# A change to a kernel

A Trainium2 kernel in raw Bass. Each change is traced through the code before it is run; then its result is given, and at the end why.

## The inputs

From the reference program:

~~~python
D_MODEL = 1024
BATCH = 1
SEQ = 128
DEPTH = 2
DEC_BATCH = 1
DEC_SEQ = 1024
PAST_LEN = 128
GRID_W = 64
N_EVEN = (DEPTH + 1) // 2
N_ODD = DEPTH // 2
A_WIDTH = D_MODEL // 2
A_HEADS = 4
A_HEAD_DIM = A_WIDTH // A_HEADS
F_MIN = 1e-30
B_WIDTH = D_MODEL - A_WIDTH
HYENA_ORDER = 2
FILTER_EMB = 33
FILTER_HID = 64
SHORT_CONV = 3
DECAY_TARGET = 1e-2
FAST_DECAY = 0.3
SLOW_DECAY = 1.5
C_HEADS = 4
C_HEAD_DIM = D_MODEL // C_HEADS
ROPE_BASE = 10000.0
N_EXPERTS = 16
EXPERT_FF = 1408
CAP_FACTOR = 2
CHUNK = 64
LN_EPS = 1e-5
DN_ALPHA = (2 * DEPTH) ** 0.25
DN_BETA = (8 * DEPTH) ** -0.25
EVEN_IN = 5 * A_WIDTH + 3 * B_WIDTH
ODD_IN = 4 * D_MODEL
F32 = jnp.float32
kernel_name = 'hgrn2_hyena_retention_ecmoe_diffusion_step'
~~~

The reference program's inputs, by name, type and shape:

~~~text
x_prompt: float32 [1, 128, 1024]
x_sample: float32 [1, 1024, 1024]
state_hgrn: float32 [1, 1, 2, 4, 128, 128]
state_ret: float32 [1, 1, 2, 4, 256, 256]
c: float32 [1, 1024]
c_ctx: float32 [1024]
ada_w: float32 [2, 1024, 6144]
ada_b: float32 [2, 6144]
ln_g: float32 [2, 2, 1024]
ln_b: float32 [2, 2, 1024]
even_w_in: float32 [1, 1024, 4096]
even_w_out: float32 [1, 1024, 1024]
hgrn_lb: float32 [1, 2, 512]
hgrn_norm_w: float32 [1, 512]
hyena_conv_w: float32 [1, 3, 1536]
hyena_conv_b: float32 [1, 1536]
hyena_w1: float32 [1, 33, 64]
hyena_b1: float32 [1, 64]
hyena_w2: float32 [1, 64, 64]
hyena_b2: float32 [1, 64]
hyena_w3: float32 [1, 64, 2048]
hyena_freq: float32 [1, 2, 64]
hyena_bias: float32 [1, 2, 512]
odd_w_in: float32 [1, 1024, 4096]
odd_w_out: float32 [1, 1024, 1024]
ret_decay: float32 [1, 2, 4]
moe_router: float32 [2, 1024, 16]
moe_w1: float32 [2, 16, 1024, 1408]
moe_w3: float32 [2, 16, 1024, 1408]
moe_w2: float32 [2, 16, 1408, 1024]
~~~

## The kernel

This version passes the check below. Parts that the changes do not touch are left out, as marked.

~~~python
import math
from contextlib import ExitStack
import numpy as np
import concourse.bass as bass
from concourse import mybir
F32 = mybir.dt.float32
U32 = mybir.dt.uint32
BF16 = mybir.dt.bfloat16
ALU = mybir.AluOpType
ACT = mybir.ActivationFunctionType
AX = mybir.AxisListType
P = 128
D = 1024
KD = D // P
L_LAT, L_CTX = 1024, 128
# ... lines 16 to 117 left out
def build(nc, I, O):
    ctx = ExitStack()
    with ctx:
# ... lines 121 to 129 left out
        def next_block():
            taken.clear()
            return sem("stage_done"), sem("dve_seq"), sem("act_seq")
        WORDS = 53100
        arena = ctx.enter_context(nc.sbuf_tensor("arena", [P, WORDS], F32))
# ... lines 135 to 141 left out
        def at(off, *dims, parts=P):
            n = int(np.prod(dims))
# ... lines 144 to 162 left out
        stage_done, dve_seq, act_seq = next_block()
        n_stage = {}
        def stage_end(eng, name):
# ... lines 166 to 172 left out
        class Modulation:
# ... lines 174 to 230 left out
            def pe_columns(s, pe):
                pe.wait_ge(s.evac, 6)
                for i, kind in enumerate((0, 1, 3, 4)):
# ... lines 234 to 237 left out
            def columns(s, dve, ch):
# ... lines 239 to 246 left out
                dve.engine_nop().then_inc(s.colt, 1)
        class ModulationBeside(Modulation):
# ... lines 249 to 309 left out
                b, _ = s.buffer(m)
                if m > s.EARLY:
                    sp.wait_ge(s.half, 4 * (m - s.EARLY))
                elif m >= 2:
                    sp.wait_ge(s.used, m - 1 if m < s.EARLY else m)
                sp.dma_start(s.W[b], I["ada_w"][s.l, kh * 512:(kh + 1) * 512, q * D:(q + 1) * D]
                             .rearrange("(k p) n -> p k n", p=P)).then_inc(s.wl[b], 16)
            def rows_half(s, pe, m):
                q, kh = divmod(m, 2)
                b, count = s.buffer(m)
                if m == 0:
                    pe.wait_ge(s.cond, 1)
                pe.wait_ge(s.wl[b], 16 * count)
                for k in range(4):
                    for j in range(4):
                        i = pe.matmul(PS[32 * j:32 * j + 32, 7 if q == 1 else 5, 0:256], s.condp[:, 4 * kh + k, :],
                                      s.W[b][:, k, j * 256:(j + 1) * 256], start=kh == 0 and k == 0, stop=kh == 1 and k == 3)
                i.then_inc(s.used, 1)
            def zero_cond(s, dve):
                dve.memset(s.condp, 0.0).then_inc(s.cz, 1)
            def copy_cond(s, act):
                act.wait_ge(s.cz, 1)
                act.copy(s.condp[:, :, 0:2], condT.rearrange("p c k -> p k c")).then_inc(s.cond, 1)
            def add_bias(s, dve, q):
                if q == 0:
                    dve.wait_ge(s.bl, 16)
                dve.wait_ge(s.used, 2 * q + 2 if q < 2 else s.EARLY + q - 1)
                dve.tensor_tensor(s.row[:, q, :], PS[:, 7 if q == 1 else 5, 0:256], s.row[:, q, :], ALU.add).then_inc(s.evac, 1)
            def turn_columns(s, pe, b):
                pe.wait_ge(s.evac, 6)
                if b:
                    pe.wait_ge(s.colt, b)
                for i, kind in enumerate(((0, 1), (3, 4))[b]):
                    for h in range(2):
                        m = pe.transpose(PS[:, 5, (i * 2 + h) * P:(i * 2 + h) * P + P], s.row[:, kind, h * P:h * P + P], ident)
                m.then_inc(s.colf, 1)
            def take_columns(s, dve, ch, b):
                dve.wait_ge(s.colf, b + 1)
                for i in range(2):
                    ps = PS[:, 5, i * 256:i * 256 + 256].rearrange("p (h j w) -> p j h w", h=2, j=4)
                    m = dve.tensor_copy(modc[s.l][:, 2 * b + i, :, :].rearrange("p (j h) c -> p j h c", h=2), ps[:, :, :, 0:2])
                ch.link(m)
                v = modc[s.l][:, 2 * b + 1, :, :].rearrange("p a b -> p (a b)")
                ch.link(dve.tensor_scalar(v, v, 1.0, None, ALU.add))
                dve.engine_nop().then_inc(s.colt, 1)
        U_TURNS = {(12, 1, 1): (0, 1), (13, 0, 1): (2,), (13, 1, 1): (3,), (14, 0, 1): (4,), (14, 1, 1): (5,),
                   (15, 0, 0): (6,), (15, 0, 1): (7,), (15, 1, 0): (8,)}
        U_EVACS = {12: (0, 1, 2), 13: (3, 4), 14: (5, 6)}
        FOLDED, UP_DOWN, TAPS = 512 + L_CTX, (slice(0, 64), slice(64, P)), (0, 1, 2, 3, 4, 6, 5, 7)
        class Front:
            def __init__(s, mod, u, hgrn):
                s.mod, s.u, s.hgrn = mod, u, hgrn
                hgrn.front = s
                o = [24576]
                def take(n):
                    o[0] += n
                    return o[0] - n
                s.spec = at(16384, 4, 2, 8, P)
                s.dec = at(take(4096), 8, 512)
                taps, tapc = [take(4096)], take(1024)
                s.hst = [at(take(1024), 2, 512) for _ in range(2)]
                taps.append(take(4096))
                s.tap = [at(a, 2, 8, 256) for a in taps]
                s.hdn = at(take(FOLDED), FOLDED)
                s.w3 = at(take(2048), 2, 2, 512)
                x, y, z = take(TOK), take(TOK), take(TOK)
                s.z, s.arg, s.rnd = at(x, TOK, parts=33), at(y, FOLDED), at(z, FOLDED)
                s.prod = [at(x + b * 512, 2, 256) for b in range(2)]
                s.prodc = at(x, 2, 512)
                s.even = [at(y + b * 512, 512) for b in range(2)]
                s.even2 = [at(z + b * 512, 512) for b in range(2)]
                s.w1, s.w2 = at(take(64), 64, parts=33), at(take(64), 64)
                s.v4, s.c4 = at(take(64), 64, parts=4), at(take(4), 4)
                s.drow = at(take(1024), 2, 512, parts=1)
                s.specc, s.decc = at(take(256), 2, P), at(take(512), 512)
                hstc = take(1024)
                s.tapc, s.hstc = at(tapc, 2, 512), at(hstc, 2, 512)
                u.x = [at(9216 + t * D, D) for t in range(7)] + [at(tapc, D), at(hstc, D)]
                assert o[0] + 2048 <= FREE, o
                sm = lambda n: sem(f"fr_{n}")
# ... lines 390 to 395 stand in the diff
            def sync(s, sp):
                m = s.mod
                for dst, src in ((ident, I["ident"]), (s.v4[0:1, :], I["hyena_b1"][0:1, :]),
                                 (s.v4[1:2, :], I["hyena_b2"][0:1, :]), (s.v4[2:4, :], I["hyena_freq"][0]),
                                 (s.z, I["z"]), (s.w1, I["hyena_w1"][0]), (s.w2[0:64, :], I["hyena_w2"][0]),
                                 (s.w2[64:P, :], I["hyena_w2"][0])):
                    sp.dma_start(dst, src).then_inc(s.ld, 16)
                m.load_cond(sp)
                for half in UP_DOWN:
                    sp.dma_start(s.w3[half], I["hyena_w3"][0].rearrange("h (o d c) -> h o d c", o=2, d=2)).then_inc(s.w3l, 16)
                for dst, src in ((s.dec, I["decay_lat"]), (s.drow, I["hyena_bias"][0:1]),
                                 (s.decc, I["decay_ctx"]), (s.specc, I["spec_ctx"])):
                    sp.dma_start(dst, src).then_inc(s.dl, 16)
                for kt in (0, 2, 1, 3):
                    if kt == 1:
                        m.load(sp, 0)
                    sp.dma_start(s.spec[:, kt], I["spec_lat"][kt]).then_inc(s.spl[kt], 16)
                m.load_bias(sp)
                m.load(sp, 1)
                m.load(sp, 2)
                n = 0
                for r in range(4):
                    for kt in range(4):
                        if r == 0 and kt in (1, 3):
                            sp.wait_ge(s.se, n + 1)
                            o = kt // 2
                        n += 2 if r == 0 and kt == 0 else (2 if r == 0 else 1)
                        sp.wait_ge(s.se, n)
                        i = 4 * r + kt
                        if kt % 2 and i < 15:
                            s.store(sp, r, kt)
                        if r == 0 and kt in (1, 3):
                            for half in range(2):
                                sp.dma_start(specD[2 * (kt // 2) + half, 8],
                                             s.hstc[:, :, half * 256:half * 256 + 256]).then_inc(s.stc, 16)
                        if i in (1, 3, 5):
                            m.load(sp, 3 + i // 2)
                        if i == 9:
                            sp.wait_ge(m.full, 6)
                            sp.wait_ge(s.stc, 64)
                            s.u.load(sp)
                        if i == 10:
                            m.store(sp)
                        if i == 11:
                            sp.wait_ge(s.te, 32)
                            for j in range(5):
                                s.hgrn.weights(sp, 0, j)
            def store(s, sp, r, kt):
                for t in range(2):
                    sp.dma_start(specD[r, kt // 2 + 2 * t::4][0:2].rearrange("b p c n -> p b (c n)"),
                                 s.hst[t]).then_inc(s.st[t], 16)
            def store_last(s, sp):
                sp.wait_ge(s.se, s.step(3, 3) + 1)
                s.store(sp, 3, 3)
            def wait_stored(s, sp):
                for b in range(2):
                    sp.wait_ge(s.st[b], 16 * 8)
                sp.wait_ge(s.stc, 64)
                sp.wait_ge(s.mod.st, 64)
            def pe_taps(s, pe, r, i):
                n, o, cs = 8 * r + i, r // 2, slice(r % 2 * 256, r % 2 * 256 + 256)
                if n >= 2:
                    pe.wait_ge(s.te, n - 1)
                j, half = TAPS[i], UP_DOWN[i % 2]
                start, step = (j // 2 * 2, 4) if j < 4 else (j % 2 * 256 + 1, 2)
                pe.matmul(PS[:, n % 2, :], s.hdn[half, start:start + 127 * step + 1:step], s.w3[half, o, :, cs],
                          start=True, stop=True).then_inc(s.tf, 1)
            def pe(s, pe):
                m = s.mod
                pe.wait_ge(s.ld, 128)
                for half in UP_DOWN:
                    mm = pe.matmul(PS[half, 6, 0:4], s.v4, ident[0:4, 0:4], start=True, stop=True)
                mm.then_inc(s.full, 1)
                for layer in range(2):
                    if layer:
                        pe.wait_ge(s.hok, 2)
                    for n, w in enumerate((512, 128)):
                        for half in UP_DOWN:
                            if layer:
                                lhs, rhs = s.w2[half, :], s.hdn[half, n * 512:n * 512 + w]
                            else:
                                t0 = L_LAT if n else half.start * 8
                                lhs, rhs = s.w1, s.z[:, t0:t0 + w]
                            mm = pe.matmul(PS[half, 3 * layer + n, 0:w], lhs, rhs, start=True, stop=True)
                    mm.then_inc(s.full, 1)
                    if layer == 0:
                        m.pe_cond(pe)
                pe.wait_ge(s.hok, 3)
                pe.wait_ge(s.w3l, 32)
                for j in range(8):
                    s.pe_taps(pe, 0, j)
                m.rows(pe, 0)
                n = 0
                for r in range(4):
                    tap = s.tap[r % 2]
                    for kt in range(4):
                        if r == 0:
                            o = kt // 2
                            b = 2 + n % 2 * 2
                            if n >= 2:
                                pe.wait_ge(s.se, n - 1)
                            if kt % 2 == 0:
                                for d in range(2):
                                    mm = pe.matmul(PS[:, b + d, :], s.hdn[UP_DOWN[d], 512:FOLDED], s.w3[UP_DOWN[d], o, d, :],
                                                   start=True, stop=True)
                            else:
                                pe.wait_ge(s.se, n - 1)
                                pe.wait_ge(s.dl, 64)
                                for d in range(2):
                                    mm = pe.matmul(PS[:, b + d, :], s.specc[:, d, :], s.tapc[:, d, :], start=True, stop=True)
                            mm.then_inc(s.sf, 1)
                            n += 1
                        if r + 1 < 4:
                            for j in (2 * kt, 2 * kt + 1):
# ... lines 510 to 515 stand in the diff
                            if odd:
                                pe.wait_ge(s.spl[pair + 2], 16)
                        b = 2 + n % 2 * 2
                        if n >= 2:
                            pe.wait_ge(s.se, n - 1)
                        for q in range(2):
                            tile, j0, w = (pair + 2 * q, 4, 4) if odd else (pair, 2 * q, 2)
                            for d in range(2):
                                for j in range(w):
                                    mm = pe.matmul(PS[:, b + q, d * 256:d * 256 + 256], s.spec[:, tile, d, j0 + j, :],
                                                   tap[:, d, j0 + j, :], start=j == 0, stop=j == w - 1)
                                if q == 0 and d == 1 and odd:
                                    mm.then_inc(s.hf, 1)
                                if q == 1 and d == 1:
                                    mm.then_inc(s.sf, 1)
                                for turn in U_TURNS.get((4 * r + kt, q, d), ()):
                                    s.u.turn(pe, turn)
                        n += 1
                        if 4 * r + kt in (1, 3, 5, 7, 9):
                            m.rows(pe, 1 + (4 * r + kt) // 2)
                        if 4 * r + kt == 10:
                            m.pe_columns(pe)
            def act(s, act, ch):
                m = s.mod
                act.wait_ge(s.full, 1)
                act.copy(s.c4, PS[:, 6, 0:4]).then_inc(s.hok, 1)
                m.act_cond(act)
                for layer in range(2):
                    act.wait_ge(s.a1, layer + 1)
                    act.activation(s.hdn, s.arg, ACT.Sin).then_inc(s.hok, 1)
                act.wait_ge(s.hok, 3)
                for q in range(8):
                    n = s.step(q // 2, q % 2 * 2)
                    act.wait_ge(s.sf, n + 1)
                    if q >= 2:
                        act.wait_ge(s.se, s.step((q - 2) // 2, q % 2 * 2 + 1) + 1)
                    act.copy(s.even[q % 2], PS[:, 2 + n % 2 * 2, :]).then_inc(s.ev, 1)
                    if q == 6:
                        for turn in range(0, 5):
                            s.u.evac(act, turn, 0)
                for turn in range(5, 9):
                    s.u.evac(act, turn, 0)
            def step(s, r, kt):
                return 4 * r + 4 + kt if r else 2 * kt + 1
            def dve_taps(s, dve, ch, r, i):
                j = TAPS[i]
# ... lines 562 to 575 stand in the diff
                for layer in range(2):
                    dve.wait_ge(s.hok, layer + 1)
                    dve.wait_ge(s.full, layer + 2)
                    for n, w in enumerate((512, 128)):
                        mm = dve.tensor_scalar(s.arg[:, n * 512:n * 512 + w], PS[:, 3 * layer + n, 0:w],
                                               s.c4[:, layer:layer + 1], s.c4[:, 2 + layer:3 + layer], ALU.add, ALU.mult)
                    ch.link(mm)
                    ch.link(dve.tensor_scalar(s.rnd, s.arg, 1.0 / (2 * math.pi), None, ALU.mult))
                    ch.link(dve.tensor_scalar(s.rnd, s.rnd, BIG, None, ALU.add))
                    ch.link(dve.tensor_scalar(s.rnd, s.rnd, -BIG, None, ALU.add))
                    hi = 6.28125
                    ch.link(dve.scalar_tensor_tensor(s.arg, s.rnd, -hi, s.arg, ALU.mult, ALU.add))
                    ch.link(dve.scalar_tensor_tensor(s.arg, s.rnd, -(2 * math.pi - hi), s.arg, ALU.mult, ALU.add))
                    dve.tensor_scalar(s.arg, s.arg, 3.1415925, -3.1415925, ALU.min, ALU.max).then_inc(s.a1, 1)
                    if layer == 0:
                        dve.wait_ge(s.a1, 1)
                dve.wait_ge(s.dl, 64)
                dve.wait_ge(s.hok, 3)
                for j in range(8):
                    s.dve_taps(dve, ch, 0, j)
                m.add_bias(dve, 0)
                n = 0
                for r in range(4):
                    for kt in range(4):
                        if r == 0:
                            o = kt // 2
                            dve.wait_ge(s.sf, n + 1)
                            ps = PS[:, 2 + n % 2 * 2:4 + n % 2 * 2, :]
# ... lines 604 to 609 stand in the diff
                                dve.tensor_tensor(s.tapc[:, 0, :], p[:, 0, :], p[:, 1, :], ALU.add)
                                ch.link(dve.tensor_tensor(s.tapc[:, 1, :], p[:, 0, :], p[:, 1, :], ALU.subtract))
                            else:
                                if o:
                                    dve.wait_ge(s.stc, 32)
                                ch.link(dve.tensor_copy(s.hstc, ps))
                            dve.engine_nop().then_inc(s.se, 1)
                            n += 1
                        if r + 1 < 4:
                            for j in (2 * kt, 2 * kt + 1):
                                s.dve_taps(dve, ch, r + 1, j)
                        i, q = 4 * r + kt, 2 * r + kt // 2
                        even = (s.even[q % 2], s.even2[q % 2])
                        if kt % 2 == 0:
                            dve.wait_ge(s.sf, n + 1)
                            dve.wait_ge(s.ev, q + 1)
                            second = PS[:, 3 + n % 2 * 2, :]
                            ch.link(dve.tensor_tensor(even[1], even[0], second, ALU.subtract))
                            ch.link(dve.tensor_tensor(even[0], even[0], second, ALU.add))
                        else:
                            for t in range(2):
                                if t == 0:
                                    dve.wait_ge(s.hf, q + 1)
                                else:
                                    dve.wait_ge(s.sf, n + 1)
                                if q:
                                    dve.wait_ge(s.st[t], 16 * q)
                                odd = PS[:, 2 + t + n % 2 * 2, :]
                                dve.tensor_tensor(s.hst[t][:, 0, :], even[t], odd, ALU.add)
                                m_ = dve.tensor_tensor(s.hst[t][:, 1, :], even[t], odd, ALU.subtract)
                                if i == 15 and t == 0:
                                    for turn in range(7, 9):
                                        s.u.evac(dve, turn, 1)
                            ch.link(m_)
                        dve.engine_nop().then_inc(s.se, 1)
                        n += 1
                        if i in (1, 3, 5, 7, 9):
                            m.add_bias(dve, 1 + i // 2)
                        if i == 10:
                            m.columns(dve, ch)
                        for turn in U_EVACS.get(i, ()):
                            s.u.evac(dve, turn, 1)
        def modulate_tile(eng, out, psum, l, kind, k, lat, act):
            g = 0 if lat else 1
            sc, sh = modc[l][:, kind + 1, k, g:g + 1], modc[l][:, kind, k, g:g + 1]
            if act:
                return eng.activation(out, psum, ACT.Identity, bias=sh, scale=sc)
            return eng.tensor_scalar(out, psum, sc, sh, ALU.mult, ALU.add)
        class MixerInput:
            def __init__(s, uT, mod):
                s.uT, s.mod = uT, mod
                s.ld, s.full = sem("u_in"), sem("u_full")
                s.done = [sem("u_evac_act"), sem("u_evac_dve")]
            def load(s, sp):
                for t in (NL, *range(NL)):
                    sp.dma_start(s.x[t], rows_of(t, 0)).then_inc(s.ld, 16)
            def turn(s, pe, n):
                if n == 0:
                    pe.wait_ge(s.ld, 16 * NT)
                elif n == 1:
                    pe.wait_ge(s.mod.colt, 1)
                else:
                    for d in s.done:
                        pe.wait_ge(d, n - 1)
                for i in range(KD):
                    t, k = (i, n - 1) if n else (NL, i)
                    m = pe.transpose(PS[:, n % 2 * 6 + i // 4, i % 4 * P:i % 4 * P + P],
                                     s.x[t][:, k * P:(k + 1) * P], ident)
                m.then_inc(s.full, 1)
            def evac(s, eng, n, half):
                bank = n % 2 * 6 + half
                eng.wait_ge(s.full, n + 1)
                if n == 0:
                    if half == 0:
                        eng.wait_ge(s.mod.colt, 1)
                    for k in range(half * 4, half * 4 + 4):
                        m = modulate_tile(eng, s.uT[:, k, L_LAT:TOK], PS[:, bank, k % 4 * P:k % 4 * P + P], 0, 0, k,
                                          False, half == 0)
                else:
                    m = modulate_tile(eng, s.uT[:, n - 1, half * 512:half * 512 + 512], PS[:, bank, :], 0, 0, n - 1,
# ... lines 690 to 706 left out
        class Hgrn:
# ... lines 708 to 968 left out
            def dve(s, dve, ch):
                s.begin(dve, ch, 0)
                dve.wait_ge(s.cld, 32)
                for h in range(A_H):
# ... lines 973 to 978 left out
                    for l in range(7):
# ... lines 980 to 990 left out
                        if l == 0:
                            dve.engine_nop().then_inc(s.tfree, 1)
# ... lines 993 to 1023 left out
        class HyenaIn:
# ... lines 1025 to 1302 left out
            def pool(s, pool):
                for n in range(4):
                    s.weight_sums(pool, n)
        class HyenaSplit:
# ... lines 1307 to 1350 left out
            def sync(s, sp):
# ... lines 1352 to 1354 left out
                for r in range(1, 4):
                    for n, t in enumerate(s.PAIRS):
# ... lines 1357 to 1369 left out
            def pe_forward(s, pe, r, lo, hi):
                cs = slice(r % 2 * 256, r % 2 * 256 + 256)
                for f in range(lo, hi):
# ... lines 1373 to 1379 left out
                    for q in range(2):
# ... lines 1381 to 1385 left out
                        for a, ts in enumerate(steps):
# ... lines 1387 to 1400 left out
            def pe_inverse(s, pe, r, lo, hi):
                for j in range(lo, hi):
# ... lines 1403 to 1407 left out
                    for q in range(1 if j == 4 else 2):
                        out = PS[:, 6 + n % 2, q * 256:q * 256 + 256]
                        if j < 2:
                            for i, t in enumerate(s.PAIRS):
# ... lines 1412 to 1429 left out
            def pe_out(s, pe, half, ct):
# ... lines 1431 to 1440 left out
                for q in range(2):
                    for i, t in enumerate(s.PAIRS):
# ... lines 1443 to 1554 left out
            def dve_ctx(s, dve, ch, r, last):
# ... lines 1556 to 1566 left out
                dve.engine_nop().then_inc(s.cx, 1)
                dve.tensor_tensor(G[:, 0, :], A[:, 0, :], B[:, 0, :], ALU.subtract)
                ch.link(dve.tensor_tensor(G[:, 1, :], A[:, 1, :], B[:, 1, :], ALU.add))
                dve.engine_nop().then_inc(s.cx, 1)
            def dve_inverse(s, dve, ch, r, j, last=None):
# ... lines 1572 to 1592 left out
                dve.engine_nop().then_inc(s.ye, 1)
            def dve_out(s, dve, ch, n):
# ... lines 1595 to 1606 left out
                dve.engine_nop().then_inc(s.oe, 1)
# ... lines 1608 to 1634 left out
            def pool(s, pool):
                for r in range(4):
                    GA, GC, GB = s.GA[r % 2], s.GC[r % 2], s.GB[r % 2]
                    if r >= 2:
                        pool.wait_ge(s.yf, 5 * (r - 1))
                    for i, t in enumerate(s.PAIRS):
                        n = 4 * r + i
                        R, B = s.R[n % 2], s.pb[n % 2]
                        pool.wait_ge(s.bv, n + 1)
                        if n >= 2:
                            pool.wait_ge(s.gev, n - 1)
                        pool.tensor_tensor(R[:, :, 1, :], B[:, :, 0, :], B[:, :, 1, :], ALU.subtract).then_inc(s.pq, 1)
                        pool.wait_ge(s.qv, n + 1)
                        pool.wait_ge(s.pq, n + 1)
                        pool.tensor_tensor(GA[:, t], R[:, 0], R[:, 1], ALU.subtract).then_inc(s.ga, 1)
                        if i % 2 == 0 and n:
                            pool.wait_ge(s.g4, n)
                        pool.tensor_tensor(s.ge[i % 2], R[:, 0], R[:, 1], ALU.add).then_inc(s.gev, 1)
                        if i % 2:
                            pool.wait_ge(s.gev, n + 1)
                            pool.tensor_tensor(GC[:, i // 2], s.ge[0], s.ge[1], ALU.add).then_inc(s.g4, 1)
                            pool.tensor_tensor(GB[:, i // 2], s.ge[0], s.ge[1], ALU.subtract).then_inc(s.g4, 1)
# ... lines 1657 to 1660 left out
        class Tail:
# ... lines 1662 to 1711 left out
            def sync(s, sp):
# ... lines 1713 to 1720 left out
                for i, n in enumerate(("ln_g", "ln_b")):
# ... lines 1722 to 1750 left out
            def pool(s, pool):
                pool.wait_ge(s.lns, 1)
                for i in range(NL):
                    s.residual(pool, i)
                s.merge(pool)
# ... lines 1756 to 1765 left out
            def merge(s, pool):
# ... lines 1767 to 1804 left out
                for i, h in enumerate((64, 32, 16, 8, 4, 2, 1)):
# ... lines 1806 to 1963 left out
            def dve_half(s, dve, ch, i, n):
# ... lines 1965 to 1968 left out
                dve.engine_nop().then_inc(s.ge, 1)
# ... lines 1970 to 1994 left out
            def dve_aff(s, dve, ch, i):
# ... lines 1996 to 1998 left out
                dve.engine_nop().then_inc(s.ae, 1)
            def dve_low(s, dve, ch):
                dve.wait_ge(s.af, 1)
                ch.link(dve.tensor_copy(s.low, PS[0:LOW, 7, 0:256]))
                dve.engine_nop().then_inc(s.ae, 1)
# ... lines 2004 to 2012 left out
            def dve(s, dve, ch):
# ... lines 2014 to 2028 left out
                dve.engine_nop().then_inc(s.cok, 1)
                first, last = s.low, s.affT[:, HALF:L_LAT]
                done = 0
                for i in range(NT):
                    if i:
                        ch.link(s.dve_half(dve, ch, i, 0))
                    if i and i < NT:
                        dve.wait_ge(s.tf, i)
                        dve.engine_nop().then_inc(s.ud, 1)
# ... lines 2038 to 2044 left out
                    if i == NT - 1:
                        ch.link(dve.tensor_copy(s.pos[0], s.ind[0]))
                        dve.engine_nop().then_inc(s.lo, 1)
# ... lines 2048 to 2061 left out
                dve.engine_nop().then_inc(s.ud, 1)
# ... lines 2063 to 2069 left out
                for b, v in enumerate((s.posc, s.valc)):
# ... lines 2071 to 2077 left out
                dve.engine_nop().then_inc(s.hk, 1)
# ... lines 2079 to 2081 left out
                dve.engine_nop().then_inc(s.hk, 1)
# ... lines 2083 to 2090 left out
                dve.engine_nop().then_inc(s.ch, 1)
# ... lines 2092 to 2094 left out
        class Experts:
# ... lines 2096 to 2153 left out
            def pool(s, pool):
                s.gather(pool, 0)
                for e in range(E_N):
                    if e + 1 < E_N:
                        if e:
                            pool.wait_ge(s.xt, e)
                        s.gather(pool, e + 1)
                    pool.wait_ge(s.te, 2 * e + 2)
                    if e:
                        pool.wait_ge(s.sc, 16 * e)
                    pool.indirect_dma_start(yD, bass.IndirectOffsetOnAxis(s.idx[:, e:e + 1], 0), s.out, None,
                                            compute_op=ALU.add).then_inc(s.sc, 16)
# ... lines 2166 to 2341 left out
        class MoeEnd:
# ... lines 2343 to 2424 left out
            def pool(s, pool):
                for i in range(NT - 1):
                    o = s.o[i]
                    if i in s.ON_POOL:
                        pool.wait_ge(s.na, i + 1)
                        pool.tensor_tensor(o, o, s.ln[:, 0, :], ALU.mult).then_inc(s.pg, 1)
                        pool.wait_ge(s.pg, s.ON_POOL.index(i) + 1)
                    else:
                        pool.wait_ge(s.mg, s.gains(i + 1))
                    pool.tensor_tensor(o, o, s.ln[:, 1, :], ALU.add).then_inc(s.done, 1)
# ... lines 2435 to 2437 left out
        class LayerInput:
# ... lines 2439 to 2462 left out
            def sync_rows(s, sp):
                for i, n in enumerate(("ln_g", "ln_b")):
# ... lines 2465 to 2475 left out
            def pool(s, pool):
                pool.wait_ge(s.ll, 32)
                for i in range(NT):
                    pool.wait_ge(s.na, i + 1)
                    if i >= 2:
                        pool.wait_ge(s.hs[i % 2], 16 * (i // 2))
                    pool.tensor_tensor(s.out[i % 2], s.x[i % 6], s.ln[:, 0, :], ALU.mult).then_inc(s.hm, 1)
                    pool.wait_ge(s.hm, i + 1)
                    pool.tensor_tensor(s.out[i % 2], s.out[i % 2], s.ln[:, 1, :], ALU.add).then_inc(s.ho, 1)
# ... lines 2485 to 2521 left out
            def fold(s, dve, ch):
# ... lines 2523 to 2527 left out
                dve.engine_nop().then_inc(s.cok, 1)
        class Retention:
# ... lines 2530 to 2612 left out
            def sync(s, sp):
# ... lines 2614 to 2629 left out
                for h in range(C_H):
# ... lines 2631 to 2634 left out
                    for i, d in enumerate((1, 0)):
# ... lines 2636 to 2668 left out
            def pool(s, pool):
                s.feed.pool(pool)
                s.key_sums(pool, 0)
                s.query_decays(pool, 0)
                for h in range(1, C_H):
                    pool.wait_ge(s.of, NT * h - 1)
                    s.key_sums(pool, h)
                    s.gate_sums(pool, h)
# ... lines 2677 to 2774 left out
            def pe_keys(s, pe, h):
# ... lines 2776 to 2780 left out
                for j, W in enumerate((W1, W2)):
# ... lines 2782 to 2819 left out
            def late_gates(s, pe):
                for i, t in enumerate(LATE):
# ... lines 2822 to 2999 left out
            def act_late(s, act):
                for i, t in enumerate(LATE):
# ... lines 3002 to 3037 left out
            def dve_decay(s, dve, ch, h, part):
# ... lines 3039 to 3046 left out
                elif part == 1:
                    dve.wait_ge(s.dok, 2 * h + 1)
                    ch.link(dve.tensor_tensor(dm, dm, s.dist[:, 1, :], ALU.mult))
                    dve.engine_nop().then_inc(s.dreq, 1)
                else:
# ... lines 3052 to 3054 left out
                    dve.engine_nop().then_inc(s.mok, 1)
# ... lines 3056 to 3107 left out
            def rotate(s, dve, ch, h, i, q, k):
# ... lines 3109 to 3127 left out
                dve.engine_nop().then_inc(s.pe_, 1)
# ... lines 3129 to 3168 left out
            def dve(s, dve, ch):
# ... lines 3170 to 3172 left out
                for h in range(C_H):
# ... lines 3174 to 3187 left out
                            if c < NL - 1:
                                dve.wait_ge(s.ub, u - 2)
                            dve.scalar_tensor_tensor(s.Sb[:, c - 1, a, :], s.Sb[:, c, a, :], gc[1],
                                                     PS[:, s.UPD[(u - 1) % 4], 0:256], ALU.mult, ALU.add).then_inc(s.ub, 1)
                    for a in range(2):
                        u += 1
                        dve.wait_ge(s.uf, u)
                        dve.tensor_copy(s.Sf[1][:, a, :], PS[:, s.UPD[(u - 1) % 4], 0:256]).then_inc(s.ub, 1)
                    for c in range(NT):
                        n = h * NT + c
                        if c < NL:
                            if c == 0:
                                dve.wait_ge(s.st, 64 * h + 32)
                            else:
                                dve.wait_ge(s.of, n)
                            for a in range(2):
                                u += 1
                                dve.wait_ge(s.uf, u)
                                U = PS[:, s.UPD[(u - 1) % 4], 0:256]
                                if c < NL - 1:
                                    if c:
                                        dve.wait_ge(s.ub, u - 2)
                                    dve.scalar_tensor_tensor(s.Sf[(c + 1) % 2][:, a, :], s.Sf[c % 2][:, a, :], gc[0],
                                                             U, ALU.mult, ALU.add).then_inc(s.ub, 1)
                                else:
                                    dve.tensor_copy(s.Sf[0][:, a, :], U).then_inc(s.ub, 1)
                        o = PS[:, s.OUT[n % 2], 0:256]
                        dve.wait_ge(s.of, n + 1)
                        st = s.stt[:, 0:6]
                        ch.link(dve.bn_stats(st, o))
                        ch.link(dve.bn_aggr(s.stt[:, 6:8], st))
                        dve.tensor_scalar(s.stt[:, 8:9], s.stt[:, 7:8], EPS, None, ALU.add).then_inc(s.var, 1)
                        dve.wait_ge(s.sd, n + 1)
                        ch.link(dve.reciprocal(s.stt[:, 10:11], s.stt[:, 9:10]))
                        if n >= 2:
                            dve.wait_ge(s.yf, n - 1)
                        ch.link(dve.tensor_scalar(s.rp[n % 2], o, s.stt[:, 6:7], s.stt[:, 10:11],
                                                  ALU.subtract, ALU.mult))
                        dve.engine_nop().then_inc(s.oe, 1)
                        dve.tensor_tensor(s.rp[n % 2], s.rp[n % 2], s.g[:, c, :], ALU.mult).then_inc(s.yo, 1)
        uT0 = at(0, KD, TOK)
        yT0 = at(33792, KD, TOK)
        hv, hx1 = at(24576, NT, 512), at(29184, NT, 512)
        h0, h1 = at(0, NT, D), at(18432, NT, D)
        uT1, yT1 = at(0, KD, TOK), at(9216, KD, TOK)
        def picks(o):
            n = E_N + 1
            return at(o, NT, E_N), (at(o + 144, n).bitcast(U32), at(o + 144 + n, n), at(o + 144 + 2 * n, 2, P))
        aff0, pick0 = picks(9216)
        aff1, pick1 = picks(27648)
        wts0, wts1 = (29184, 16384), (0, 4096)
        conv0 = HyenaSplit(hv, hx1, yT0, wts0)
        mod0 = Modulation(0, [at(b * 8192, KD, D) for b in range(2)], FREE - 2048)
        hyena0 = HyenaIn(uT0, 9216, hv, hx1, yT0, conv0)
        hgrn0 = Hgrn(uT0, yT0, 9216, 43008, 33792 + 4 * TOK, hyena0)
        blocks = [[
            Front(mod0, MixerInput(uT0, mod0), hgrn0), hgrn0, hyena0, conv0,
        ]]
        next_block()
        end_ln = at(2048, 2, D)
        end_in = [(end_ln[:, i, :], I[n][1, 1:2, :].to_broadcast((P, D))) for i, n in enumerate(("ln_g", "ln_b"))]
        first_cols = at(RET_COLS, 2, KD)
        ring = [at(RET_COLS + 16 + b * KD * 256, KD, 256) for b in range(3)]
        first_in = [(first_cols, I["ln_cols"][0, 1])] + [(ring[b], odd_piece(0, j)) for b, j in enumerate((2, 3, 0))]
        experts0 = Experts(0, pick0, 9728, 33792, 36096, 38144, 10240, ModulationBeside(1, 39168, 24576, 0), first_in)
        tail0 = Tail(0, yT0, h0, wts0, 24576, 43008, aff0, pick0, experts0, 26624, (22016, 23040))
        conv0.tail = tail0
        blocks.append([tail0, experts0])
        next_block()
        mixer1 = Retention(uT1, yT1, 18432, wts1, ring, LayerInput(1, uT1, 23040, experts0.yc, first_cols, indirect[0][2]))
        experts1 = Experts(1, pick1, 28160, 0, 11520, 13568, 36352, None, end_in)
        tail1 = Tail(1, yT1, h1, wts1, 40320, 42368, aff1, pick1, experts1, 34304, (8192, 51800))
        mixer1.tail = tail1
        blocks.append([
            mixer1, tail1, experts1,
            MoeEnd(1, 20480, 2048, experts1.yc, indirect[1][2]),
        ])
        nums = sorted(v.num for v in pool)
        assert nums == list(range(nums[0], nums[-1] + 1))
        for i, stages in enumerate(blocks):
# ... lines 3268 to 3274 stand in the diff
        def _(sp):
            for s in stages:
                s.sync(sp)
                stage_end(sp, "sp")
        @block.gpsimd
        def _(pool):
            for s in stages:
                if isinstance(s, with_pool):
                    s.pool(pool)
                stage_end(pool, "pool")
        @block.tensor
        def _(pe):
            for s in stages:
                s.pe(pe)
                stage_end(pe, "pe")
        @block.scalar
        def _(act):
            ch = Chain(act, act_seq)
            for s in stages:
                s.act(act, ch)
                stage_end(act, "act")
        @block.vector
        def _(dve):
            ch = Chain(dve, dve_seq)
            for s in stages:
                s.dve(dve, ch)
                stage_end(dve, "dve")
OUTS = {"y_prompt": (1, L_CTX, D), "y_sample": (1, L_LAT, D),
        "new_state_hgrn": (1, 1, 2, A_H, P, P), "new_state_ret": (1, 1, 2, C_H, C_HD, C_HD)}
def hgrn_panels(w):
    w = w[0, :, :5 * AW].reshape(KD, P, 5, A_H, P)[:, :, (0, 2, 3, 1, 4)]
    return np.ascontiguousarray(w.transpose(3, 1, 2, 0, 4).reshape(A_H, P, 5, KD, P))
def expert_panels(w1, w3, w2):
    out = np.empty((DEPTH, E_N, KF, P, 3, KD, P), np.float32)
    for q, w in enumerate((w1, w3)):
        out[:, :, :, :, q] = np.asarray(w).reshape(DEPTH, E_N, KD, P, KF, P).transpose(0, 1, 4, 3, 2, 5)
    out[:, :, :, :, 2] = np.asarray(w2).reshape(DEPTH, E_N, KF, P, KD, P)
    return out.reshape(DEPTH, E_N, KF, P, 3 * D)
def bias_strips(b):
    out = np.zeros((DEPTH, 4, 32, 6, 256), np.float32)
    out[:, :, 0:2] = b.reshape(DEPTH, 6, 4, 256).transpose(0, 2, 1, 3)[:, :, None]
    return out.reshape(DEPTH, P, 6, 256)
def kernel(**inputs):
    from concourse import bacc
    from concourse.bass_utils import run_bass_kernel_spmd
    nc = bacc.Bacc("TRN2", target_bir_lowering=False, num_devices=1)
    arrays = {n: np.ascontiguousarray(a) for n, a in inputs.items() if n != "hgrn_lb" and n[:5] != "moe_w"}
    arrays["expert_panels"] = expert_panels(inputs["moe_w1"], inputs["moe_w3"], inputs["moe_w2"])
    norms = np.stack([arrays["ln_g"], arrays["ln_b"]], 2)
    arrays["ln_cols"] = np.ascontiguousarray(norms.reshape(DEPTH, 2, 2, KD, P).transpose(0, 1, 4, 2, 3))
    arrays.update({n: np.ascontiguousarray(a) for n, a in CONST.items()})
    arrays["hgrn_w"] = hgrn_panels(arrays["even_w_in"])
    arrays["ada_bias"] = bias_strips(arrays.pop("ada_b"))
    I = {n: nc.dram_tensor(n, a.shape, F32, kind="ExternalInput").ap() for n, a in arrays.items()}
    O = {n: nc.dram_tensor(n + "_out", shape, F32, kind="ExternalOutput").ap() for n, shape in OUTS.items()}
    build(nc, I, O)
    r = run_bass_kernel_spmd(nc, [arrays], core_ids=[0])
    return tuple(r.results[0][n + "_out"] for n in OUTS)
~~~

## The check

Each version is built for the chip and then run in the instruction-level simulator with its race detector on. The run must end, and the outputs must be finite and agree with the reference within bounds. A version can fail by a data race, a semaphore race, a deadlock, NaN or inf, wrong values, a read of memory that it has not written, or a refusal by the build. The simulator fills memory that was never written with NaN and refuses most reads of bytes that still belong to an earlier tile.

## Change 1, to the kernel above

~~~diff
--- before.py
+++ after.py
@@ -390,6 +390,7 @@
                 s.ld, s.w3l, s.dl, s.spl = sm("in"), sm("w3_in"), sm("decay_in"), [sm(f"spec_in{n}") for n in range(4)]
                 s.full, s.a1, s.hok = sm("mlp_full"), sm("arg"), sm("mlp_ok")
                 s.tf, s.te = sm("tap_full"), sm("tap_evac")
+                s.pr, s.tp = sm("tap_product"), sm("tap_sum")
                 s.sf, s.se, s.ev = sm("spec_full"), sm("spec_evac"), sm("spec_even")
                 s.hf = sm("spec_first_half")
                 s.st, s.stc = [sm(f"stored{b}") for b in range(2)], sm("ctx_stored")
@@ -510,6 +511,8 @@
                                 s.pe_taps(pe, r + 1, j)
                         if kt == 0:
                             pe.wait_ge(s.te, 8 * (r + 1))
+                            if r == 0:
+                                pe.wait_ge(s.tp, 8)
                         pair, odd = divmod(kt, 2)
                         if r == 0:
                             pe.wait_ge(s.spl[pair], 16)
@@ -562,14 +565,25 @@
                 n, o, cs = 8 * r + i, r // 2, slice(r % 2 * 256, r % 2 * 256 + 256)
                 p, tap = s.prod[n % 2], s.tap[r % 2]
                 dve.wait_ge(s.tf, n + 1)
+                if 2 <= n < 10:
+                    dve.wait_ge(s.tp, n - 1)
                 dec = s.dec[:, j:j + 1, cs].to_broadcast((P, 2, 256))
                 ch.link(dve.tensor_tensor(p, PS[:, n % 2, :].rearrange("p (d c) -> p d c", d=2), dec, ALU.mult))
                 if j == 0:
                     dve.memset(p[0:1, 1, :], 0.0)
                     ch.link(dve.tensor_tensor(p[0:1, 0, :], p[0:1, 0, :], s.drow[:, o, cs], ALU.add))
-                dve.tensor_tensor(tap[:, 0, j, :], p[:, 0, :], p[:, 1, :], ALU.add)
+                if r:
+                    dve.tensor_tensor(tap[:, 0, j, :], p[:, 0, :], p[:, 1, :], ALU.add)
+                else:
+                    dve.engine_nop().then_inc(s.pr, 1)
                 ch.link(dve.tensor_tensor(tap[:, 1, j, :], p[:, 0, :], p[:, 1, :], ALU.subtract))
                 dve.engine_nop().then_inc(s.te, 1)
+            def pool(s, pool):
+                tap = s.tap[0]
+                for n, j in enumerate(TAPS):
+                    p = s.prod[n % 2]
+                    pool.wait_ge(s.pr, n + 1)
+                    pool.tensor_tensor(tap[:, 0, j, :], p[:, 0, :], p[:, 1, :], ALU.add).then_inc(s.tp, 1)
             def dve(s, dve, ch):
                 m = s.mod
                 m.dve_cond(dve)
@@ -604,6 +618,7 @@
                             if kt % 2 == 0:
                                 p = s.prodc
                                 dec = s.decc.rearrange("p (d c) -> p d c", d=1).to_broadcast((P, 2, 512))
+                                dve.wait_ge(s.tp, 8)
                                 ch.link(dve.tensor_tensor(p, ps, dec, ALU.mult))
                                 dve.memset(p[0:1, 1, :], 0.0)
                                 ch.link(dve.tensor_tensor(p[0:1, 0, :], p[0:1, 0, :], s.drow[:, o, :], ALU.add))
@@ -3268,7 +3283,7 @@
             if i:
                 nc.all_engine_barrier(sems_to_clear=range(nums[0], nums[-1] + 1))
                 n_stage.clear()
-            run_block(nc, stages, stage_end, (Tail, Experts, MoeEnd, Retention, HyenaIn, HyenaSplit), act_seq, dve_seq)
+            run_block(nc, stages, stage_end, (Front, Tail, Experts, MoeEnd, Retention, HyenaIn, HyenaSplit), act_seq, dve_seq)
 def run_block(nc, stages, stage_end, with_pool, act_seq, dve_seq):
     with nc.Block() as block:
         @block.sync
~~~

### Trace

1. The diff, hunk by hunk.
 - Constructor: two new semaphores, `s.pr` ("tap_product") and `s.tp` ("tap_sum").
 - `pe`: at `kt == 0`, when `r == 0`, an extra `pe.wait_ge(s.tp, 8)` follows the wait on `s.te`.
 - `dve_taps`: for n = 2..9 a wait `s.tp >= n - 1` stands before the product. For r = 0 the sum into `tap[:, 0, j, :]` gives way to an `engine_nop` that increments `s.pr`.
 - New `Front.pool`: eight GpSimd adds into `s.tap[0][:, 0, j, :]`, each incrementing `s.tp`.
 - `dve`: `dve.wait_ge(s.tp, 8)` before each write of `s.prodc`.
 - `run_block` call: `Front` joins the tuple of stages that have a Pool part.

2. Names. Does `s.pr`, `s.tp` or `pool` clobber something in `Front`? The printed attributes include `prod`, `prodc`, `tap`, `tapc`, `tf`, `te`, `sf`, `se`, `st`, `spl`; none equals `pr` or `tp`. The method's parameter `pool` shadows the outer list of semaphores only inside the method, which does not use that list. `TAPS` is defined before the class. `isinstance(s, with_pool)` now accepts the `Front` object, which is the first stage of block 0. Nothing collides.

3. Operands of the Pool add. `p = s.prod[n % 2]` has shape [P, 2, 256], so `p[:, 0, :]` and `p[:, 1, :]` are [P, 256]; `tap[:, 0, j, :]` is [P, 256] of `at(a, 2, 8, 256)`. All three come from the SBUF arena in F32. The Trainium skill states that GpSimd cannot reach PSUM, and no PSUM operand is present. The add is plain fp32 `tensor_tensor`, a form that other stages already issue on this engine. It is legal, and the value is the same sum.

4. Product to Pool. For n = 0, j = 0: DVE links the product, issues `dve.memset(p[0:1, 1, :], 0.0)`, links the bias add on `p[0:1, 0, :]`, then issues the nop with `s.pr` → 1. Can the memset, which is not itself linked, still be pending when Pool reads row 0 of half 1? It precedes the linked add on the same queue, and the Trainium skill describes VectorE's queue as strict FIFO. The nop is also an `engine_nop`, which the skill says reaches the engine, and it stands after the linked add. For n = 1 (j = 1) there is no memset: linked product, nop, `s.pr` → 2. Pool's `pool.wait_ge(s.pr, n + 1)` asks for 1, 2, ..., 8, one per tap. The `Chain` body is left out, but its printed use, link followed by nop, is the pattern behind `s.te` too. The read of `p` is therefore fenced.

5. Order of taps. DVE takes `j = TAPS[i]`, and at r = 0, n = i. Pool enumerates the same tuple, so trip 5 uses j = 6 on both sides and trip 6 uses j = 5. The tap slot and `prod[n % 2]` agree on all eight trips.

6. Reuse of `prod`. DVE at n writes `prod[n % 2]`, last read by Pool at n - 2. `s.tp` becomes n - 1 when the Pool add of trip n - 2 completes.
 - n = 2 waits for 1: trip 0 is done.
 - n = 5 waits for 4: trip 3 is done.
 - n = 7 waits for 6: trip 5 is done.
 - n = 8 (r = 1, i = 0) waits for 7; n = 9 waits for 8: trips 6 and 7 are done.
 From n = 10 on, the previous user is DVE alone, whose subtract is linked. The boundary is right.

7. `prodc` at `at(x, 2, 512)` covers words x..x+1023, which is both `prod` buffers (x and x + 512, 512 words each). Its first write comes after the r = 0 taps, perhaps with Pool trips 6 and 7 unfinished. `dve.wait_ge(s.tp, 8)` stands directly before that product, so the alias is closed. At kt = 2 the same wait is already met.

8. `tap[0]` towards PE. `s.te` now counts only the subtract half. Who still reads `s.te` as "tap complete"? `pe_taps` waits for n - 1 to overwrite PSUM bank `n % 2`; only DVE's product reads that bank, and its link precedes the `s.te` increment, so that meaning survives. The spectrum matmuls read `tap[:, d, ...]` at both d; they now stand behind both `s.te >= 8` and `s.tp >= 8`. For r = 2 the sums are back on DVE and `s.te >= 24` covers them. SP's `s.te >= 32` before the HGRN weights comes after DVE trips that themselves waited for `s.tp >= 8`, so Pool's accesses are ordered transitively.

9. Reuse of `tap[0]` at r = 2: DVE writes it in the r = 1 loop, after the `s.tp >= 8` wait at r = 0, so no overlap of writes with Pool. PE's r = 0 reads precede DVE's r = 0, kt = 3 step, which waits for `s.sf`; this is unchanged. During r = 0 Pool writes half 0 and DVE half 1 of the tap: disjoint bytes. Both only read `p` while they overlap.

10. Deadlock. DVE at n needs Pool trip n - 2, which needs `s.pr >= n - 1`, issued by DVE at n - 2, before this wait. Pool needs nothing else. PE's taps 8 and 9 wait for `s.te` 7 and 8, produced in DVE's first eight taps, before DVE's `s.tp >= 8` wait. PE's own `s.tp` wait follows those matmuls and the first context matmul that gives `s.sf` 1. The chain is acyclic.

11. Semaphore use. `s.pr` is incremented only by DVE and `s.tp` only by Pool, one per instruction. Could a later Pool add complete first? The Trainium skill says each Q7 core starts N + 1 after its share of N and that completion needs all eight cores, so `s.tp` counts in order. No Pool add reads another Pool add's output. The bodies of `sem` and `stage_end` are left out; the total number of semaphores cannot be formed, and `stage_end(pool, "pool")` was already called for this stage.

12. SBUF port sharing between DVE and GpSimd is a lock and costs only time. No arena space is added.

13. Weighing: no fault was found. The riskiest new access is Pool's late read of `prod` while DVE turns to the alias `prodc`; `dve.wait_ge(s.tp, 8)` closes it. The next is PE reading `tap[0]` half 0, closed by `pe.wait_ge(s.tp, 8)`. The remaining doubt lies in the unseen semaphore allocation. The forecast is that the version passes.

Verdict before the run: it passes the check (chance of passing: 91 in 100).

### Result

The version passed the check.

## Why change 1 passed

A near version failed with a data race:

~~~text
RaceCondition: Single-core race (core 0)
WRITE(arena) without proper synchronization with prior op READ(arena) which is Pool instruction #12, but this WRITE is only synchronized with Pool instructions through #11.
Prior Instruction I-306 :  PL TensorTensor wait:S[fr_tap_product]>=7 out=[dt.float32@arena_set+29952:[[53100, 128], [1, 256]]] in=[dt.float32@arena_set+42624:[[53100, 128], [1, 256]], dt.float32@arena_set+42880:[[53100, 128], [1, 256]]] op=AluOpType.add  update:S[fr_tap_sum]++1
[cut]
~~~

From that version to this one:

~~~diff
--- before.py
+++ after.py
@@ -619,4 +619,5 @@
                                 p = s.prodc
                                 dec = s.decc.rearrange("p (d c) -> p d c", d=1).to_broadcast((P, 2, 512))
+                                dve.wait_ge(s.tp, 8)
                                 ch.link(dve.tensor_tensor(p, ps, dec, ALU.mult))
                                 dve.memset(p[0:1, 1, :], 0.0)
~~~

The easiest place to break is the alias between `s.prodc = at(x, 2, 512)` and the two `s.prod` buffers: both cover the 1024 words from x = 42624. The Pool adds now read `prod` after DVE has moved on. The last wait in the r = 0 taps, at n = 7, asks for `s.tp >= 6`, so Pool trips 6 and 7 may still be reading when DVE starts the first context product. The added `dve.wait_ge(s.tp, 8)` directly before that product orders the write of `p` behind all eight Pool reads.

The near version lacks only that line. Its message names a Pool add waiting for `fr_tap_product` >= 7, which is trip n = 6. That add reads words 42624 and 42880, the two halves of `prod[0]`, and writes 29952 = 28672 + 5 × 256, the slot of `TAPS[6]` = 5. "only synchronized with Pool instructions through #11" fits the wait for 6 adds, with trip 6 as #12. The message cuts off the write; the `s.prodc` product is the likely one.

The deciding rule comes from the code and the message: an overwrite must wait for the last reader on another engine, under whichever name it read. The remaining uses are closed by `dve.wait_ge(s.tp, n - 1)` and PE's `pe.wait_ge(s.tp, 8)`.

On a chip. No chip run of this version is shown, and a pass in the simulator leaves that open.

The trace in hindsight. The forecast was right. Step 7 decided it: it found that `prodc` covers both `prod` buffers, that trips 6 and 7 could be unfinished, and that the wait for 8 closes this; the near version's message bears this out for trip 6, with the write itself cut off, and the one added wait removed the race. Step 13 named the same access as the riskiest. Recounted: the waits of step 6, the PE waits of 7 and 8 in step 10, and 24 in step 8. Step 4 rested on the left-out `Chain` body, step 11 on the left-out `sem` and `stage_end`. The result settles the open doubt over semaphore allocation for this build.

To carry over. When an operation moves to another engine, find every name that aliases its input buffers and check that the next writer under each name waits for the last of the moved reads; a wait inside the rotating loop stops short by the buffer depth.
